# A change to a kernel

A Trainium2 kernel in raw Bass for eight cores. Each change is traced through the code before it is run; then its result is given, and at the end why.

## The inputs

From the reference program:

~~~python
D_MODEL = 1024
BATCH = 8
SEQ = 2048
DEPTH = 1
DEC_BATCH = 128
DEC_SEQ = 4
PAST_LEN = 16384
N_META = 16
MIX_WIDTH = D_MODEL
C_CONV = MIX_WIDTH // 2
C_POOL = MIX_WIDTH - C_CONV
CONV_WIDTH = 31
CONV_HIST = CONV_WIDTH - 1
POOL_WINDOWS = (2, 4, 8, 16)
N_POOL_GROUPS = len(POOL_WINDOWS)
POOL_GROUP = C_POOL // N_POOL_GROUPS
POOL_HIST = max(POOL_WINDOWS) - 1
D_IN = 2 * C_CONV + C_POOL
D_FF = ((8 * D_MODEL // 3 + 127) // 128) * 128
EPS = 1e-6
def setup_inputs(seed: int = 0) -> dict:
    key = jax.random.key(seed)
    ks = jax.random.split(key, 24)
    n = jax.random.normal
    f = jnp.float32
    def gain(k, shape):
        return 1.0 + 0.05 * n(k, shape, f)
    return {
        "x_prompt": n(ks[0], (BATCH, SEQ, D_MODEL), f),
        "x_sample": n(ks[1], (DEC_BATCH, DEC_SEQ, D_MODEL), f),
        "state_conv": 0.5 * n(ks[2], (DEPTH, DEC_BATCH, CONV_HIST, C_CONV), f),
        "state_pool": n(ks[3], (DEPTH, DEC_BATCH, POOL_HIST, C_POOL), f),
        "meta_tokens": n(ks[4], (N_META, D_MODEL), f),
        "norm_ffn1": gain(ks[5], (DEPTH, D_MODEL)),
        "w_ffn1_gate": n(ks[6], (DEPTH, D_MODEL, D_FF), f) * D_MODEL ** -0.5,
        "w_ffn1_up": n(ks[7], (DEPTH, D_MODEL, D_FF), f) * D_MODEL ** -0.5,
        "w_ffn1_down": n(ks[8], (DEPTH, D_FF, D_MODEL), f) * D_FF ** -0.5,
        "norm_mix": gain(ks[9], (DEPTH, D_MODEL)),
        "w_in": n(ks[10], (DEPTH, D_MODEL, D_IN), f) * D_MODEL ** -0.5,
        "b_in": 0.02 * n(ks[11], (DEPTH, D_IN), f),
        "w_dw": n(ks[12], (DEPTH, CONV_WIDTH, C_CONV), f) * CONV_WIDTH ** -0.5,
        "b_dw": 0.02 * n(ks[13], (DEPTH, C_CONV), f),
        "ln_conv_g": gain(ks[14], (DEPTH, C_CONV)),
        "ln_conv_b": 0.02 * n(ks[15], (DEPTH, C_CONV), f),
        "w_pool": n(ks[16], (DEPTH, N_POOL_GROUPS, POOL_GROUP, POOL_GROUP), f) * POOL_GROUP ** -0.5,
        "pool_scale": gain(ks[17], (DEPTH, C_POOL)),
        "w_out": n(ks[18], (DEPTH, MIX_WIDTH, D_MODEL), f) * MIX_WIDTH ** -0.5,
        "b_out": 0.02 * n(ks[19], (DEPTH, D_MODEL), f),
        "norm_ffn2": gain(ks[20], (DEPTH, D_MODEL)),
        "w_ffn2_gate": n(ks[21], (DEPTH, D_MODEL, D_FF), f) * D_MODEL ** -0.5,
        "w_ffn2_up": n(ks[22], (DEPTH, D_MODEL, D_FF), f) * D_MODEL ** -0.5,
        "w_ffn2_down": n(ks[23], (DEPTH, D_FF, D_MODEL), f) * D_FF ** -0.5,
        "norm_final": gain(jax.random.fold_in(key, 99), (D_MODEL,)),
    }
~~~

## The kernel

This version passes the check below. Parts that the changes do not touch are left out, as marked.

~~~python
import numpy as np
import concourse.bass as bass
import concourse.mybir as mybir
from contextlib import ExitStack
from concourse.bass_utils import run_bass_kernel_spmd
F32 = mybir.dt.float32
BF16 = mybir.dt.bfloat16
AF = mybir.ActivationFunctionType
ALU = mybir.AluOpType
D = 1024
KC = 8
DFF = 2816
JC = 22
CC = 512
NMETA = 16
SEQ = 2048
# ... lines 17 to 19 left out
ST = NSS * DSEQ
T = PT + ST
# ... lines 22 to 30 left out
BLOCKS = (tuple(range(0, 8)), tuple(range(8, 17)))
NB = 17
C_BIN, C_BDW, C_LNG, C_LNB, C_PSC, C_WDW = 0, 12, 16, 20, 24, 28
NCONST = C_WDW + CONV_W * 4
NW = 12
# ... lines 36 to 42 stand in the diff
CV = (1, 2)
LN_AT = (4, 3)
class Signal:
    def __init__(self, es, nc, name, events, step=1):
        self.s = es.enter_context(nc.semaphore(name))
        self.step = step
        self.value = {e: (i + 1) * step for i, e in enumerate(events)}
    def at(self, event):
        return self.value[event]
    def total(self):
        return len(self.value) * self.step
def rows_of(b):
    return min(128, T - b * 128)
def group_of(b):
    return 0 if b < 8 else 1
def local(b):
    return b * 128 - COL0[group_of(b)]
def segments(b):
    out = []
    c = b * 128
    end = c + rows_of(b)
    while c < end:
        if c < NMETA:
            e = min(end, NMETA)
            out.append(("meta", c, c - b * 128, e - c))
        elif c < PT:
            e = min(end, PT)
            out.append(("p", c - NMETA, c - b * 128, e - c))
        else:
            e = end
            out.append(("s", c - PT, c - b * 128, e - c))
        c = e
    return out
def blocks_in(G, t):
    c, n = TILES[G][t]
    return [b for b in BLOCKS[G] if local(b) < c + n and local(b) + rows_of(b) > c]
def halves(G):
    b0, b1 = BLOCKS[G][-2:]
    return [(b, i) for b in BLOCKS[G][:-2] for i in range(2)] + [(b0, 0), (b1, 0), (b0, 1), (b1, 1)]
def gu_order(f, G):
    nt = len(TILES[G])
    if (f, G) != (0, 1):
        return [(j, t) for t in range(nt) for j in (0, 1)] + [(j, t) for j in range(2, JC) for t in range(nt)]
    return [(j, t) for j in range(JC) for t in range(nt)]
# ... lines 87 to 93 left out
ALLJ = tuple(range(JC))
UNITS = (gu_units(0, 0, ALLJ) + gu_units(0, 1, (0,)) + z_units(0) + gu_units(0, 1, ALLJ[1:]) + z_units(1)
         + gu_units(1, 0, ALLJ) + gu_units(1, 1, ALLJ))
UNIT_NO = {u: n for n, u in enumerate(UNITS)}
# ... lines 98 to 105 left out
DSEQ_PE = (down_seq(0, 0) + cv_seq(0) + q_seq(0) + down_seq(0, 1) + cv_seq(1) + [("o", b, h) for b in BLOCKS[0] for h in range(2)]
           + q_seq(1) + down_seq(1, 0) + [("o", b, h) for b in BLOCKS[1] for h in range(2)] + down_seq(1, 1))
DNO = {x: n for n, x in enumerate(DSEQ_PE)}
# ... lines 109 to 112 left out
           + [("win", 1, c) for c in range(6)] + [("dg", 1, i) for i in range(CV[1])] + [("wout", 0, k) for k in range(OSL)] + [("gu", 1, 0, j) for j in ALLJ] + [("wd", 1, 0, k) for k in range(DSL)]
           + [("wout", 1, k) for k in range(OSL)] + [("gu", 1, 1, j) for j in ALLJ] + [("wd", 1, 1, k) for k in range(DSL)])
WNO = {w: n for n, w in enumerate(WEIGHTS)}
VISITS = ([("n1", b) for b in range(NB)] + [("d1", b) for b in range(NB)] + [("out", b) for b in BLOCKS[0]]
          + [("d2", b) for b in BLOCKS[0]] + [("out", b) for b in BLOCKS[1]] + [("d2", b) for b in BLOCKS[1]])
VNO = {v: n for n, v in enumerate(VISITS)}
NORMED = [v for v in VISITS if v[0] != "d2"]
XNO = {v: n for n, v in enumerate(NORMED)}
KIND = {"n1": 0, "d1": 1, "out": 2}
POOLED = PH + HMAX
def sg_users():
    users = []
    first = {}
    for u in UNITS:
        first[u] = len(users)
        if u[0] != "z":
            users.append(u)
        elif u[2] < 4:
# ... lines 131 to 133 left out
def build_program():
    nc = bass.Bass("TRN2", target_bir_lowering=False)
    def din(name, shape):
        return nc.dram_tensor(name, list(shape), F32, kind="ExternalInput").ap()
    def dout(name, shape):
        return nc.dram_tensor(name, list(shape), F32, kind="ExternalOutput").ap()
    xp = din("xp", (SEQ, D))
    xs = din("xs", (ST, D))
    meta = din("meta", (NMETA, D))
# ... lines 143 to 146 left out
    wgu = [din("wgu1", (JC, 128, WSLOT)), din("wgu2", (JC, 128, WSLOT))]
# ... lines 148 to 155 left out
    gains = {k: din(k, (128, D)) for k in ("g1", "gm", "g2", "gf", "bout")}
    yp = dout("yp", (SEQ, D))
    ys = dout("ys", (ST, D))
# ... lines 159 to 164 left out
    xr = nc.dram_tensor("xr", [T, D], F32).ap()
    es = ExitStack()
    def sb(name, shape, dt=F32):
        return es.enter_context(nc.sbuf_tensor("sb_" + name, list(shape), dt))
    def pst(name, shape, dt=F32):
        return es.enter_context(nc.psum_tensor(name, list(shape), dt))
    with es:
        ring = [sb(f"w{i}", (128, WSLOT), BF16) for i in range(NW)]
        hbuf = sb("h", (128, JC * HMAX), BF16)
        xT_t = [sb("xa", (128, KC * NG[0]), BF16), sb("xb", (128, KC * NG[1]), BF16)]
        stg = [sb(f"stg{i}", (128, D)) for i in range(NSTG)]
# ... lines 176 to 182 stand in the diff
        cbf_t = [sb(f"cbf{i}", (128, 512), BF16)[:, :] for i in range(2)]
        csq_t = [sb(f"csq{i}", (128, 512), BF16)[:, :] for i in range(2)]
        usext = sb("usext", (128, 4, NSS, CH + DSEQ), BF16)
        psext = sb("psext", (128, 4, NSS, PH + DSEQ))
        consts = sb("consts", (128, NCONST))
        hb = sb("hb", (128, 8))
        ident = sb("ident", (128, 128), BF16)
        ones_ln = sb("ones_ln", (128, 128), BF16)
        invc = sb("invc", (128, 4 * 16))
        epsc = sb("epsc", (128, 8))
        ident32 = sg_t[0][:, 0:128]
        wpool_b = sb("wpool_b", (128, 4, 128), BF16)
        ss = sb("ss", (128, len(VISITS)))
        sd = sb("sd", (128, len(VISITS)))
        rs = sb("rs", (128, len(VISITS)))
        dd16 = sb("dd16", (128, 16))
        utail = sb("utail", (128, 4, CH))
        usnew = sb("usnew", (128, 4, ST))
        ptail = sb("ptail", (128, 4, PH))
        psnew = sb("psnew", (128, 4, ST))
# ... lines 203 to 210 left out
        o = JC * HMAX // 2 - 6 * POOLED - 2 * NSS * (PH + DSEQ)
# ... lines 212 to 214 left out
        o += 2 * POOLED
        ssums_t = [h32[:, o + i * NSS * (PH + DSEQ):o + (i + 1) * NSS * (PH + DSEQ)].rearrange("p (s n) -> p s n", n=PH + DSEQ)
                   for i in range(2)]
        cnv = [xT[G][:, 0:KC:2, :] for G in range(2)]
        cbf_t += [sg_t[0][:, 0:256].bitcast(BF16), sg_t[0][:, 256:512].bitcast(BF16)]
        csq_t += [sg_t[2][:, 0:256].bitcast(BF16), sg_t[2][:, 256:512].bitcast(BF16)]
        ln_rstd, ln_mr = sg_t[1], sg_t[3]
        def cc(col):
            return consts[:, col:col + 1]
        def seqs(x):
            return x.rearrange("p (s i) -> p s i", i=DSEQ)
        def gu_w(n, a, kc):
            return ring[n % NW][:, (a * KC + kc) * 128:(a * KC + kc + 1) * 128]
        def flat_w(n0, flat):
# ... lines 229 to 236 left out
        def sig(name, events, step=1):
            return Signal(es, nc, name, events, step)
        d_const = sig("d_const", ["ident", "consts"], 16)
        d_invc = sig("d_invc", ["invc", "psext"], 16)
# ... lines 241 to 247 stand in the diff
        def out_pieces(v):
            if v[0] == "n1":
                return []
            if v[0] == "d2":
                return [x for x in segments(v[1]) if x[0] != "meta"]
            return [("r", v[1] * 128, 0, rows_of(v[1]))]
        d_x = [sig(f"d_x{i}", [(v, k) for n, v in enumerate(VISITS) if n % NSTG == i for k in range(len(pieces(v)))], 16) for i in range(NSTG)]
        d_st = [sig(f"d_st{i}", [(v, k) for n, v in enumerate(VISITS) if n % NSTG == i for k in range(len(out_pieces(v)))], 16)
                for i in range(NSTG)]
        d_old = sig("d_old", range(2), 16)
        d_new = sig("d_new", ["ncp", "npp", "ncs", "nps"], 16)
        pe_g = sig("pe_g", UNITS)
        pe_u = sig("pe_u", UNITS)
        pe_d = sig("pe_d", DSEQ_PE)
        pe_wd = sig("pe_wd", [("wd", 0, 0, k) for k in range(DSL - 1)] + [("wd", 0, 1, k) for k in range(DSL - 1)]
                    + [("wout", 0, k) for k in (0, 2)] + [("wd", 1, 0, k) for k in range(DSL - 1)] + [("wout", 1, k) for k in (0, 2)]
# ... lines 264 to 270 left out
        a_ss = sig("a_ss", VISITS)
        a_sd = sig("a_sd", VISITS)
# ... lines 273 to 282 left out
        v_rs = sig("v_rs", VISITS)
        v_xn = sig("v_xn", NORMED)
        x_steps = []
        for f, G in ((0, 0), (0, 1), (2, 0), (1, 0), (2, 1), (1, 1)):
            x_steps += [((f"d{f + 1}", b), i) for b, i in halves(G)] if f < 2 else [(("out", b), i) for b in BLOCKS[G] for i in range(2)]
        v_x = sig("v_x", x_steps)
        v_y = sig("v_y", [v for v in VISITS if v[0] == "d2"])
        conv_order = [(G, c, k) for G in range(2) for p in (0, 2) for k in range(4 * CV[G], CONV_W) for c in (p, p + 1)]
        v_cv = sig("v_cv", conv_order)
        v_hist = sig("v_hist", range(4))
        v_ut = sig("v_ut", range(4))
# ... lines 294 to 300 stand in the diff
            return d_w[n % NW].s, d_w[n % NW].at(n)
        def weight_used(n):
            w = WEIGHTS[n]
            if w[0] == "gu":
# ... lines 305 to 308 left out
                return pe_d.s, pe_d.at(cv_seq(w[1])[-1])
            if w in pe_wd.value:
                return pe_wd.s, pe_wd.at(w)
            if w[0] == "wd":
                return pe_d.s, pe_d.at(("d", w[1], BLOCKS[w[2]][-1], 1))
            return pe_d.s, pe_d.at(("o", BLOCKS[w[1]][-1], w[2] // 2))
        def x_landed(v):
            x = d_x[VNO[v] % NSTG]
            return x.s, x.at((v, len(pieces(v)) - 1))
        def stored(v):
            x = d_st[VNO[v] % NSTG]
# ... lines 320 to 325 stand in the diff
        @block.tensor
        def _(e):
            def free_pair(u):
                n = UNIT_NO[u]
                if n < 2:
                    return None, None
                was = UNITS[n - 2]
                if was[0] == "z":
                    return (a_g.s, a_g.at(was)), (a_b.s, a_b.at(was))
                return (a_g.s, a_g.at(was)), (v_un.s, v_un.at(was))
            def unit(u, w):
                kind, G, j, t = u
# ... lines 338 to 340 left out
                if j == 0:
                    k = "d1" if kind == "z" else norm_kind(kind)
# ... lines 343 to 360 left out
            def free_d(x):
                n = DNO[x]
                if n >= 2:
                    was = DSEQ_PE[n - 2]
                    if was[0] == "d":
                        e.wait_ge(v_x.s, v_x.at(((f"d{was[1] + 1}", was[2]), was[3])))
                    elif was[0] == "o":
                        e.wait_ge(v_x.s, v_x.at((("out", was[1]), was[2])))
                    elif was[0] == "q":
                        e.wait_ge(a_q.s, a_q.at(was))
                    else:
                        e.wait_ge(a_cv.s, a_cv.at(was))
            def down(f, b, half):
                G = group_of(b)
                rows = rows_of(b)
                c0 = local(b)
                n0 = WNO["wd", f, G, 0]
                t_of = [t for t, (tc, n) in enumerate(TILES[G]) if tc < c0 + rows][-1]
                x = ("d", f, b, half)
                free_d(x)
                for j in range(JC):
                    flat = half * JC + j
                    if half == 0:
                        e.wait_ge(v_un.s, v_un.at((f"f{f}", G, j, t_of)))
                    if b == BLOCKS[G][0] and flat % 4 == 0:
                        e.wait_ge(*weight_landed(n0 + flat // 4))
                    ins = e.matmul(psd[DNO[x] % 2][0:rows, :], lhsT=h[:, j, c0:c0 + rows], rhs=flat_w(n0, flat), start=(j == 0), stop=(j == JC - 1))
                    if b == BLOCKS[G][-1] and flat % 4 == 3 and flat // 4 < DSL - 1:
                        ins.then_inc(pe_wd.s, 1)
                ins.then_inc(pe_d.s, 1)
            def conv(G):
# ... lines 392 to 395 left out
                if G == 1:
                    e.wait_ge(v_hist.s, v_hist.at(3))
                    e.wait_ge(d_cast.s, d_cast.total())
                for c in range(4):
                    for t, (c0, N) in enumerate(TILES[G]):
# ... lines 401 to 413 left out
            def out(b):
                G = group_of(b)
                rows = rows_of(b)
                c0 = local(b)
                n0 = WNO["wout", G, 0]
                if b == BLOCKS[G][0]:
                    e.wait_ge(a_q.s, a_q.at(q_seq(G)[-1]))
                t_of = [t for t, (tc, n) in enumerate(TILES[G]) if tc < c0 + rows][-1]
                e.wait_ge(a_c.s, a_c.at((G, t_of, 3)))
                for half in range(2):
                    x = ("o", b, half)
                    free_d(x)
                    for k in range(KC):
                        flat = half * KC + k
                        if b == BLOCKS[G][0] and flat % 4 == 0:
                            e.wait_ge(*weight_landed(n0 + flat // 4))
                        lhs = cnv[G][:, k, c0:c0 + rows] if k < 4 else qbuf[:, k - 4, c0:c0 + rows]
                        ins = e.matmul(psd[DNO[x] % 2][0:rows, :], lhsT=lhs, rhs=flat_w(n0, flat), start=(k == 0), stop=(k == KC - 1))
                        if b == BLOCKS[G][-1] and k == 3:
                            ins.then_inc(pe_wd.s, 1)
                    ins.then_inc(pe_d.s, 1)
            def transpose(v):
                n = XNO[v]
                rows = rows_of(v[1])
                e.wait_ge(v_xn.s, v_xn.at(v))
                if n >= 2:
                    e.wait_ge(a_t.s, a_t.at(NORMED[n - 2]))
                for kc in range(KC):
                    ins = e.transpose(out=pst_t[n % 2][:, kc, 0:rows], in_=xn_t[n % NXN][0:rows, kc * 128:(kc + 1) * 128], identity=ident[0:rows, 0:rows])
# ... lines 443 to 449 left out
            def ln_stats(G, t):
# ... lines 451 to 453 left out
                elif t >= 2:
# ... lines 455 to 460 left out
            def down_phase(f, G):
                g = ln_group(f, G)
                done = []
                for b, half in halves(G):
# ... lines 465 to 468 left out
                    if f == 0 and len(done) >= 2 and b < BLOCKS[G][-1]:
                        transpose(("d1", done[-2]))
                    t = len(done) - 1 - LN_AT[g] if g is not None else -1
                    if g is not None and 0 <= t < len(TILES[g]):
                        ln_stats(g, t)
            e.wait_ge(v_const.s, v_const.total())
            for b in range(4):
                transpose(("n1", b))
            for j, t in gu_order(0, 0):
                if (j, t) == (0, 1):
                    for b in range(4, 8):
                        transpose(("n1", b))
                gate_up(0, 0, j, t)
                if t == 1 and 4 <= j < 13:
                    transpose(("n1", 4 + j))
            down_phase(0, 0)
            for t in range(3):
                gate_up(0, 1, 0, t)
                if t != 1:
                    transpose(("d1", 6 + t // 2))
# ... lines 489 to 492 left out
            for j, t in gu_order(0, 1)[3:]:
                gate_up(0, 1, j, t)
                if j >= 8 and qs:
                    q(*qs.pop(0)[1:])
            down_phase(0, 1)
            for _, _, c, t in z_units(1):
                unit(("z", 1, c, t), ("win", 1, c))
                if c < 2 and t == 0:
                    transpose(("d1", 15 + c))
            conv(1)
            for i, b in enumerate(BLOCKS[0]):
# ... lines 504 to 507 left out
            for j, t in gu_order(1, 0):
# ... lines 509 to 511 left out
                if j >= 8 and qs:
                    q(*qs.pop(0)[1:])
            down_phase(1, 0)
            for i, b in enumerate(BLOCKS[1]):
# ... lines 516 to 524 left out
        def _(e):
# ... lines 526 to 530 left out
            def silu(f, G, j, t):
                u = (f"f{f}", G, j, t)
                N = TILES[G][t][1]
                dst = sg_free(u, 0)
                e.wait_ge(pe_g.s, pe_g.at(u))
                e.activation(out=dst[:, 0:N], in_=psg[UNIT_NO[u] % 2][:, 0:N], func=AF.Silu).then_inc(a_g.s, 1)
            def z(G, c, t):
# ... lines 538 to 548 left out
                for i, (bank, ready, done) in enumerate(((psg, pe_g, a_g), (psu, pe_u, a_b))):
# ... lines 550 to 554 left out
                    ins.then_inc(done.s, 1)
            def deviation(v):
                n = VNO[v]
                rows = rows_of(v[1])
                if v[0] == "n1":
# ... lines 560 to 565 stand in the diff
                e.activation(out=junk[0:rows, :], in_=stage(v)[0:rows, :], func=AF.Square, accum_out=ss[0:rows, n:n + 1]).then_inc(a_ss.s, 1)
                e.wait_ge(a_ss.s, a_ss.at(v))
                e.activation(out=sd[0:rows, n:n + 1], in_=ss[0:rows, n:n + 1], func=AF.Sqrt, scale=1.0 / D, bias=epsc[0:rows, 0:1]).then_inc(a_sd.s, 1)
            def evacuate(v):
                b = v[1]
                rows = rows_of(b)
                e.wait_ge(pe_t.s, pe_t.at(v))
                e.activation(out=xT[group_of(b)][:, :, local(b):local(b) + rows], in_=pst_t[XNO[v] % 2][:, :, 0:rows], func=AF.Copy).then_inc(a_t.s, 1)
# ... lines 574 to 578 left out
            def conv(G):
                for c in range(4):
                    for t, (c0, N) in enumerate(TILES[G]):
# ... lines 582 to 609 left out
            def ln_first(i):
                if i == 3:
                    ln_copies(0, 0)
                elif i == 4:
# ... lines 614 to 616 left out
                elif i == 5:
                    ln_mean(0, 1)
                elif i == 6:
                    ln_std(0, 1)
                elif i == 7:
                    ln_out(0, 0)
                elif i == 8:
                    ln_out(0, 1)
            def ln_second(i):
                if i == 2:
                    ln_copies(1, 0)
                elif i == 3:
# ... lines 629 to 631 left out
                elif i == 4:
                    ln_mean(1, 1)
                    ln_copies(1, 2)
                elif i == 5:
                    ln_std(1, 1)
                    ln_out(1, 0)
                    ln_mean(1, 2)
# ... lines 639 to 646 stand in the diff
                    if (f, G) == (0, 1):
                        ln_first(i)
                    if (f, G) == (1, 0):
                        ln_second(i)
            e.dma_start(out=ident32[:, :], in_=ident_d[:, :]).then_inc(d_const.s, 16)
            e.dma_start(out=consts[:, :], in_=consts_d[:, :]).then_inc(d_const.s, 16)
            e.wait_ge(v_const.s, v_const.at(0))
            e.activation(out=sd[:, len(VISITS) - 1:], in_=epsc[:, 0:1], func=AF.Sqrt)
            for b in range(4):
                deviation(("n1", b))
            for b in range(4):
                evacuate(("n1", b))
                deviation(("n1", b + 4))
            e.wait_ge(d_const.s, d_const.total())
            for j, t in gu_order(0, 0):
                silu(0, 0, j, t)
                if (j, t) == (0, 0):
                    for b in range(4, 8):
                        evacuate(("n1", b))
                if t == 0 and 3 <= j < 12:
                    deviation(("n1", 5 + j))
                if t == 1 and 4 <= j < 13:
                    evacuate(("n1", 4 + j))
            down_phase(0, 0)
            for t in range(3):
                silu(0, 1, 0, t)
                if t != 1:
                    evacuate(("d1", 6 + t // 2))
            e.wait_ge(v_hb.s, v_hb.at(0))
            for _, _, c, t in z_units(0):
# ... lines 677 to 679 left out
            for j, t in gu_order(0, 1)[3:]:
                silu(0, 1, j, t)
                if j >= 8 and qs:
                    q(*qs.pop(0)[1:])
            down_phase(0, 1)
            e.wait_ge(d_invc.s, d_invc.total())
            for _, _, c, t in z_units(1):
                z(1, c, t)
                if c < 2 and t == 0:
                    evacuate(("d1", 15 + c))
            conv(1)
            for i, b in enumerate(BLOCKS[0]):
# ... lines 692 to 695 left out
            for j, t in gu_order(1, 0):
                silu(1, 0, j, t)
                if j < 2 and t == 0:
                    evacuate(("out", 6 + j))
                if j >= 8 and qs:
# ... lines 701 to 706 stand in the diff
                if i == 1:
                    ln_out(1, 2)
            for j, t in gu_order(1, 1):
                silu(1, 1, j, t)
# ... lines 711 to 714 left out
        def _(e):
# ... lines 716 to 723 left out
            def inverse(v):
                n = VNO[v]
                rows = rows_of(v[1])
                e.wait_ge(a_sd.s, a_sd.at(v))
                e.reciprocal(out=rs[0:rows, n:n + 1], in_=sd[0:rows, n:n + 1]).then_inc(v_rs.s, 1)
                e.wait_ge(v_rs.s, v_rs.at(v))
            def normalise(v):
                n = VNO[v]
                rows = rows_of(v[1])
                inverse(v)
                gain = {"n1": gb1, "d1": gb2, "out": gb1}[v[0]]
                e.scalar_tensor_tensor(out=xn_t[XNO[v] % NXN][0:rows, :], in0=stage(v)[0:rows, :], scalar=rs[0:rows, n:n + 1], in1=gain[0:rows, :],
                                       op0=ALU.mult, op1=ALU.mult).then_inc(v_xn.s, 1)
            def residual(v, i, x, scale):
                rows = rows_of(v[1])
# ... lines 739 to 746 stand in the diff
                u = ("z", G, c, t)
                c0, N = TILES[G][t]
                Np = min(N, NP[G] - c0)
                th, ah = sg_t[SG_FIRST[u] % NSG], sg_t[(SG_FIRST[u] + 1) % NSG]
                e.wait_ge(a_g.s, a_g.at(u))
                e.wait_ge(a_b.s, a_b.at(u))
                ins = e.scalar_tensor_tensor(out=ubuf[:, c, CH + c0:CH + c0 + Np], in0=th[:, 0:Np], scalar=1.0, in1=ah[:, 0:Np], op0=ALU.add, op1=ALU.mult)
                if N > Np:
                    e.scalar_tensor_tensor(out=usext[:, c, :, CH:CH + DSEQ], in0=seqs(th[:, Np:N]), scalar=1.0, in1=seqs(ah[:, Np:N]), op0=ALU.add, op1=ALU.mult)
                    e.scalar_tensor_tensor(out=usnew[:, c, :], in0=th[:, Np:N], scalar=1.0, in1=ah[:, Np:N], op0=ALU.add, op1=ALU.mult)
                    ins = e.scalar_tensor_tensor(out=utail[:, c, :], in0=th[:, Np - CH:Np], scalar=1.0, in1=ah[:, Np - CH:Np], op0=ALU.add, op1=ALU.mult)
                ins.then_inc(v_un.s, 1)
            def conv(count):
                for _ in range(min(count, len(pending["conv"]))):
                    G, c, k = pending["conv"].pop(0)
# ... lines 762 to 767 left out
                    ins = e.scalar_tensor_tensor(out=acc, in0=ubuf[:, c, k:k + Np], scalar=cc(C_WDW + k * 4 + c), in1=acc, op0=ALU.mult, op1=ALU.add)
                    if G == 1:
                        acc = seqs(c32[G][:, c, Np:NG[G]])
                        ins = e.scalar_tensor_tensor(out=acc, in0=usext[:, c, :, k:k + DSEQ], scalar=cc(C_WDW + k * 4 + c), in1=acc, op0=ALU.mult, op1=ALU.add)
# ... lines 772 to 775 left out
            def pooled(G, g):
                w = WINS[g]
                Np = NP[G]
                src = sums_t[g % 2]
                e.wait_ge(g_sum.s, g_sum.at((G, g, "p", g)))
                ins = e.scalar_tensor_tensor(out=qbuf[:, g, 0:Np], in0=src[:, PH:PH + Np], scalar=1.0 / w, in1=pext[:, g, PH:PH + Np], op0=ALU.mult, op1=ALU.subtract)
                if G == 0:
                    ins.then_inc(v_d16.s, 1)
                    e.tensor_tensor(out=dd16[:, 0:16], in0=src[:, PH:PH + 16], in1=invc[:, g * 16:(g + 1) * 16], op=ALU.mult).then_inc(v_d16.s, 1)
# ... lines 785 to 793 left out
            def ln_var(G, t):
                N = TILES[G][t][1]
                e.wait_ge(a_mean.s, a_mean.at((G, t)))
                e.scalar_tensor_tensor(out=ln_rstd[:, 0:N], in0=psu[t % 2][:, 0:N], scalar=EPS, in1=ln_rstd[:, 0:N], op0=ALU.add, op1=ALU.subtract).then_inc(v_ln.s, 1)
# ... lines 798 to 803 left out
            def ln_scale(G, t):
                c0, N = TILES[G][t]
                x = c32[G][:, :, c0:c0 + N]
                e.wait_ge(v_ln.s, v_ln.at((G, t, 2)))
                e.tensor_tensor(out=x, in0=x, in1=ln_rstd[:, 0:N].unsqueeze(1).broadcast_to([128, 4, N]), op=ALU.mult).then_inc(v_ln.s, 1)
            def ln_shift(G, t):
                c0, N = TILES[G][t]
                x = c32[G][:, :, c0:c0 + N]
                e.wait_ge(v_ln.s, v_ln.at((G, t, 3)))
                e.tensor_tensor(out=x, in0=x, in1=ln_mr[:, 0:N].unsqueeze(1).broadcast_to([128, 4, N]), op=ALU.subtract).then_inc(v_ln.s, 1)
            def beside_first(n):
                if n < 8:
                    conv(3 - n % 2)
                if n == 7:
                    conv(len(pending["conv"]))
                    history()
                elif n == 10:
                    ln_var(0, 0)
                elif n == 11:
                    ln_inverse(0, 0)
                elif n == 12:
                    ln_scale(0, 0)
                elif n == 13:
                    ln_var(0, 1)
                    ln_shift(0, 0)
                elif n == 14:
                    ln_inverse(0, 1)
                elif n == 15:
                    ln_scale(0, 1)
                elif n == 16:
                    ln_shift(0, 1)
            def beside_second(n):
                if n < 6:
                    conv(3 if n < 5 else len(pending["conv"]))
                elif n == 8:
                    ln_var(1, 0)
                elif n == 9:
                    ln_inverse(1, 0)
                elif n == 10:
                    ln_scale(1, 0)
                elif n == 11:
                    ln_var(1, 1)
                    ln_shift(1, 0)
                elif n == 12:
                    ln_inverse(1, 1)
                elif n == 13:
                    ln_scale(1, 1)
                elif n == 14:
                    ln_var(1, 2)
                    ln_shift(1, 1)
                elif n == 15:
                    ln_inverse(1, 2)
            def down_phase(f, G):
# ... lines 857 to 870 stand in the diff
                inverse(v)
                x = stage(v)[0:rows, :]
                e.scalar_tensor_tensor(out=x, in0=x, scalar=rs[0:rows, n:n + 1], in1=gb2[0:rows, :], op0=ALU.mult, op1=ALU.mult).then_inc(v_y.s, 1)
            e.memset(epsc[:, :], EPS).then_inc(v_const.s, 1)
            e.memset(ones_ln[:, :], 1.0 / CC).then_inc(v_const.s, 1)
            e.memset(ubuf[:, :, 0:CH], 0.0).then_inc(v_const.s, 1)
            e.wait_ge(d_const.s, d_const.total())
# ... lines 878 to 880 left out
            for b in range(8):
                normalise(("n1", b))
            for j, t in gu_order(0, 0):
                hidden(0, 0, j, t)
                if t == 0 and 3 <= j < 12:
                    normalise(("n1", 5 + j))
# ... lines 887 to 893 left out
            e.wait_ge(d_invc.s, d_invc.total())
            pending["conv"] = [x for x in conv_order if x[0] == 0]
            for i, (j, t) in enumerate(gu_order(0, 1)[3:]):
# ... lines 897 to 902 left out
            e.wait_ge(d_cast.s, d_cast.total())
            for _, _, c, t in z_units(1):
                if c < 4:
                    z(1, c, t)
# ... lines 907 to 917 stand in the diff
                    pooled(1, (2, 5, 9, 14).index(i))
                else:
# ... lines 920 to 934 stand in the diff
        @block.gpsimd
        def _(e):
            sent = {"n": 0}
            def cast_load(count=1):
                for _ in range(count):
                    n = sent["n"]
                    if n >= len(WEIGHTS):
                        return
                    sent["n"] = n + 1
                    if n >= NW:
                        e.wait_ge(*weight_used(n - NW))
# ... lines 946 to 959 stand in the diff
                if G == 0:
                    e.memset(pext[:, :, 0:PH], 0.0).then_inc(g_hist.s, 1)
                else:
                    e.tensor_copy(out=pext[:, :, 0:PH], in_=ptail[:, :, :]).then_inc(g_hist.s, 1)
                e.wait_ge(g_hist.s, g_hist.at(G))
            def sums(G, g):
                L = PH + NP[G]
                if g:
                    e.wait_ge(v_dd.s, v_dd.at((G, g - 1)))
                src = pext[:, g, 0:L]
                for i in range(g + 1):
# ... lines 971 to 974 left out
                    dst = sums_t[i % 2]
                    e.tensor_tensor(out=dst[:, lo:L], in0=src[:, lo:L], in1=src[:, lo - step:L - step], op=ALU.add).then_inc(g_sum.s, 1)
                    src = dst[:, 0:L]
                if G == 1:
                    src = psext[:, g, :, :]
                    for i in range(g + 1):
# ... lines 981 to 984 left out
                        dst = ssums_t[i % 2]
                        e.tensor_tensor(out=dst[:, :, lo:], in0=src[:, :, lo:], in1=src[:, :, lo - step:PH + DSEQ - step], op=ALU.add).then_inc(g_sum.s, 1)
                        src = dst
            e.wait_ge(*x_landed(("n1", 1)))
            cast_load(2)
            e.wait_ge(a_sd.s, a_sd.at(("n1", 7)))
            cast_load(NW - 2)
# ... lines 992 to 998 stand in the diff
            for b in BLOCKS[0][-2:]:
                add_bias(b)
            cast_load(1 + 6 + CV[0])
            history(0)
            for g in range(3):
                sums(0, g)
            cast_load(3)
# ... lines 1006 to 1012 stand in the diff
            cast_load(CV[1] + OSL)
            sums(1, 1)
            cast_load(2)
            sums(1, 2)
# ... lines 1017 to 1033 stand in the diff
                    if was[0] != "n1":
# ... lines 1035 to 1085 stand in the diff
_CACHE = {}
def _consts_array(inp):
    c = np.zeros((128, NCONST), np.float32)
    def put(col, vec):
        v = np.asarray(vec, np.float32).reshape(-1, 128)
# ... lines 1091 to 1127 left out
def kernel(**inp):
# ... lines 1129 to 1135 left out
    shared = {
        "wgu1": _gu_layout(w1g, w1u, list(range(JC)), list(range(JC))),
        "wgu2": _gu_layout(w2g, w2u, list(range(JC)), list(range(JC))),
# ... lines 1139 to 1148 left out
    for k, x in (("g1", inp["norm_ffn1"][0]), ("gm", inp["norm_mix"][0]), ("g2", inp["norm_ffn2"][0]), ("gf", inp["norm_final"]),
                 ("bout", inp["b_out"][0])):
        shared[k] = np.ascontiguousarray(np.broadcast_to(np.asarray(x, np.float32), (128, D)))
    invc = np.zeros((128, 64), np.float32)
    for g, w in enumerate(WINS):
# ... lines 1154 to 1156 left out
    for c in range(8):
# ... lines 1158 to 1161 left out
        m["xs"] = np.ascontiguousarray(inp["x_sample"][c * NSS:(c + 1) * NSS].reshape(ST, D), np.float32)
# ... lines 1163 to 1167 left out
    res = run_bass_kernel_spmd(nc, in_maps, core_ids=list(range(8)))
    rs = res.results
    _CACHE["last"] = rs
    y_prompt = np.stack([rs[c]["yp"] for c in range(8)], 0)
    y_sample = np.concatenate([rs[c]["ys"].reshape(NSS, DSEQ, D) for c in range(8)], 0)
# ... lines 1173 to 1180 left out
~~~

## The check

Each version is built for the chip and then run in the instruction-level simulator with its race detector on. The run must end, and the outputs must be finite and agree with the reference within bounds. A version can fail by a data race, a semaphore race, a deadlock, NaN or inf, wrong values, a read of memory that it has not written, or a refusal by the build. The simulator fills memory that was never written with NaN and refuses most reads of bytes that still belong to an earlier tile.

## Change 1, to the kernel above

~~~diff
--- before.py
+++ after.py
@@ -36,7 +36,8 @@
 WSLOT = 2048
 DSL = 11
 OSL = 4
-NSTG = 4
+NSTG = 5
+NBO = 4
 NXN = 3
 NSG = 4
 HMAX = 1104
@@ -176,7 +177,6 @@
         xn_t = [sb(f"xn{i}", (128, D), BF16) for i in range(NXN)]
         gb1 = sb("gb1", (128, D))
         gb2 = sb("gb2", (128, D))
-        bob = sb("bob", (128, D))
         ubuf = sb("u", (128, 4, CH + HMAX), BF16)
         qbuf = sb("q", (128, 4, HMAX), BF16)
         sg_t = [sb(f"sg{i}", (128, 512)) for i in range(NSG)]
@@ -241,7 +241,7 @@
         d_cast = sig("d_cast", ["usext", "wpool"], 16)
         d_gb1 = sig("d_gb1", ["g1", "g2"], 16)
         d_gb2 = sig("d_gb2", ["gm", "gf"], 16)
-        d_bout = sig("d_bout", ["bout"], 16)
+        d_bo = [sig(f"d_bo{i}", range(i, NB, NBO), 16) for i in range(NBO)]
         d_w = [sig(f"d_w{i}", [n for n in range(len(WEIGHTS)) if n % NW == i], 16) for i in range(NW)]
         def pieces(v):
             return segments(v[1]) if v[0] in ("n1", "d1") else [("r", v[1] * 128, 0, rows_of(v[1]))]
@@ -294,7 +294,6 @@
         v_d16 = sig("v_d16", [(g, i) for g in range(4) for i in range(2)])
         v_dd = sig("v_dd", [(G, g) for G in range(2) for g in range(4)])
         v_ln = sig("v_ln", [(G, t, i) for G, t in ln_tiles for i in range(5)])
-        g_b = sig("g_b", [("d1", b) for b in BLOCKS[0]] + [("out", b) for b in BLOCKS[1]])
         g_hist = sig("g_hist", range(2))
         g_sum = sig("g_sum", [(G, g, k, i) for G in range(2) for g in range(4) for k in (("p", "s") if G else ("p",)) for i in range(g + 1)])
         def weight_landed(n):
@@ -320,6 +319,10 @@
             return x.s, x.at((v, len(out_pieces(v)) - 1))
         def stage(v):
             return stg[VNO[v] % NSTG]
+        def store(e, v):
+            for k, (kind, r0, p0, nr) in enumerate(out_pieces(v)):
+                dst = {"p": yp, "s": ys, "r": xr}[kind]
+                e.dma_start(out=dst[r0:r0 + nr, :], in_=stage(v)[p0:p0 + nr, :]).then_inc(d_st[VNO[v] % NSTG].s, 16)
         def norm_kind(f):
             return "n1" if f == "f0" else "out"
         block = es.enter_context(nc.Block())
@@ -560,6 +563,8 @@
                     e.wait_ge(*x_landed(v))
                 else:
                     e.wait_ge(v_x.s, v_x.at((v, 1)))
+                    if v[0] != "d2":
+                        store(e, v)
                 junk = xn_t[XNO[v] % NXN] if v in XNO else xn_t[n % NXN]
                 if v in XNO and XNO[v] >= NXN:
                     e.wait_ge(pe_t.s, pe_t.at(NORMED[XNO[v] - NXN]))
@@ -639,8 +644,13 @@
                 elif i == 6:
                     ln_std(1, 2)
                     ln_out(1, 1)
+            def store_y(b):
+                e.wait_ge(v_y.s, v_y.at(("d2", b)))
+                store(e, ("d2", b))
             def down_phase(f, G):
                 for i, b in enumerate(BLOCKS[G]):
+                    if (f, G) == (1, 0) and i:
+                        store_y(b - 1)
                     deviation((f"d{f + 1}", b))
                     if f == 0 and 1 <= i < len(BLOCKS[G]) - 1:
                         evacuate(("d1", b - 1))
@@ -701,6 +711,8 @@
                     q(*qs.pop(0)[1:])
             down_phase(1, 0)
             for i, b in enumerate(BLOCKS[1]):
+                if i == 0:
+                    store_y(BLOCKS[0][-1])
                 deviation(("out", b))
                 if i >= 2:
                     evacuate(("out", b - 2))
@@ -739,8 +751,6 @@
                 part = stage(v)[0:rows, i * 512:(i + 1) * 512]
                 if i == 0:
                     e.wait_ge(*x_landed(v))
-                    if v[0] == "out" and v in g_b.value:
-                        e.wait_ge(g_b.s, g_b.at(v))
                 e.wait_ge(pe_d.s, pe_d.at(x))
                 e.scalar_tensor_tensor(out=part, in0=psd[DNO[x] % 2][0:rows, :], scalar=scale, in1=part, op0=ALU.mult, op1=ALU.add).then_inc(v_x.s, 1)
             def z(G, c, t):
@@ -857,14 +867,26 @@
                 for n, (b, i) in enumerate(halves(G)):
                     v = (f"d{f + 1}", b)
                     residual(v, i, ("d", f, b, i), 0.5)
+                    if (f, G) == (0, 1):
+                        beside_first(n)
+                    if (f, G) == (1, 0):
+                        beside_second(n)
                     if i == 1 and f == 0:
                         normalise(v)
                     if i == 1 and f == 1:
                         finish(v)
-                    if (f, G) == (0, 1):
-                        beside_first(n)
-                    if (f, G) == (1, 0):
-                        beside_second(n)
+            def out_phase(G):
+                for i, b in enumerate(BLOCKS[G]):
+                    v = ("out", b)
+                    residual(v, 0, ("o", b, 0), 1.0)
+                    if i:
+                        normalise(("out", b - 1))
+                    residual(v, 1, ("o", b, 1), 1.0)
+                    if G == 1 and i == 0:
+                        ln_scale(1, 2)
+                    elif G == 1 and i == 1:
+                        ln_shift(1, 2)
+                normalise(v)
             def finish(v):
                 n = VNO[v]
                 rows = rows_of(v[1])
@@ -907,11 +929,7 @@
             pending["conv"] = [x for x in conv_order if x[0] == 1]
             conv(4)
             e.wait_ge(d_gb1.s, d_gb1.at("g2"))
-            for b in BLOCKS[0]:
-                v = ("out", b)
-                residual(v, 0, ("o", b, 0), 1.0)
-                residual(v, 1, ("o", b, 1), 1.0)
-                normalise(v)
+            out_phase(0)
             for i, (j, t) in enumerate(gu_order(1, 0)):
                 hidden(1, 0, j, t)
                 if i in (2, 5, 9, 14):
@@ -920,15 +938,7 @@
                     conv(1 if i % 5 == 4 else 2)
             e.wait_ge(d_gb2.s, d_gb2.at("gf"))
             down_phase(1, 0)
-            for i, b in enumerate(BLOCKS[1]):
-                v = ("out", b)
-                residual(v, 0, ("o", b, 0), 1.0)
-                residual(v, 1, ("o", b, 1), 1.0)
-                normalise(v)
-                if i == 0:
-                    ln_scale(1, 2)
-                elif i == 1:
-                    ln_shift(1, 2)
+            out_phase(1)
             for j, t in gu_order(1, 1):
                 hidden(1, 1, j, t)
             down_phase(1, 1)
@@ -946,14 +956,11 @@
                     e.dma_start(out=ring[n % NW][:, :], in_=w_src(n), max_dma_last_dim=8192).then_inc(d_w[n % NW].s, 16)
             def add_bias(b):
                 rows = rows_of(b)
-                if group_of(b) == 0:
-                    v = ("d1", b)
-                    e.wait_ge(v_xn.s, v_xn.at(v))
-                else:
-                    v = ("out", b)
-                    e.wait_ge(*x_landed(v))
-                x = stage(v)[0:rows, :]
-                e.tensor_tensor(out=x, in0=x, in1=bob[0:rows, :], op=ALU.add).then_inc(g_b.s, 1)
+                bo = d_bo[b % NBO]
+                e.wait_ge(*stored(("d1", b)))
+                if b >= NBO:
+                    e.wait_ge(bo.s, bo.at(b - NBO))
+                e.dma_start(out=xr[b * 128:b * 128 + rows, :], in_=gains["bout"][0:rows, :], accum_op=ALU.add, max_dma_last_dim=4096).then_inc(bo.s, 16)
             def history(G):
                 for done in (a_g, a_b):
                     e.wait_ge(done.s, done.at(z_units(G)[-1]))
@@ -992,7 +999,6 @@
             e.dma_start(out=usext[:, :, :, :].rearrange("p c s n -> p (c s n)"), in_=sconv_t[:, :], max_dma_last_dim=8192).then_inc(d_cast.s, 16)
             e.dma_start(out=wpool_b[:, :, :].rearrange("p g n -> p (g n)"), in_=wpool[:, :]).then_inc(d_cast.s, 16)
             cast_load(JC)
-            e.wait_ge(d_bout.s, d_bout.total())
             for b in BLOCKS[0][:-2]:
                 add_bias(b)
             cast_load(DSL)
@@ -1006,7 +1012,11 @@
             sums(0, 3)
             cast_load(JC - 4)
             cast_load(DSL)
+            for b in BLOCKS[1][:-2]:
+                add_bias(b)
             cast_load(6)
+            for b in BLOCKS[1][-2:]:
+                add_bias(b)
             e.wait_ge(d_invc.s, d_invc.total())
             history(1)
             sums(1, 0)
@@ -1017,17 +1027,10 @@
             cast_load(2)
             sums(1, 3)
             cast_load(JC - 4)
-            cast_load(3)
-            for i, b in enumerate(BLOCKS[1]):
-                add_bias(b)
-                if i % 2 or i > 5:
-                    cast_load()
             cast_load(len(WEIGHTS))
         @block.sync
         def _(e):
             def load(n):
-                if n >= len(VISITS):
-                    return
                 v = VISITS[n]
                 if n >= NSTG:
                     was = VISITS[n - NSTG]
@@ -1035,51 +1038,45 @@
                         e.wait_ge(*stored(was))
                     if was in XNO:
                         e.wait_ge(v_xn.s, v_xn.at(was))
-                if v[0] in ("out", "d2"):
-                    e.wait_ge(*stored(("d1" if v[0] == "out" else "out", v[1])))
+                if v[0] == "out":
+                    bo = d_bo[v[1] % NBO]
+                    e.wait_ge(bo.s, bo.at(v[1]))
+                elif v[0] == "d2":
+                    e.wait_ge(*stored(("out", v[1])))
                 for k, (kind, r0, p0, nr) in enumerate(pieces(v)):
                     src = {"meta": meta, "p": xp, "s": xs, "r": xr}[kind]
-                    e.dma_start(out=stg[n % NSTG][p0:p0 + nr, :], in_=src[r0:r0 + nr, :]).then_inc(d_x[n % NSTG].s, 16)
-            def store(n):
-                v = VISITS[n]
-                if v[0] == "n1":
-                    return
-                if v in g_b.value and v[0] == "d1":
-                    e.wait_ge(g_b.s, g_b.at(v))
-                elif v[0] == "d2":
-                    e.wait_ge(v_y.s, v_y.at(v))
-                else:
-                    e.wait_ge(v_x.s, v_x.at((v, 1)))
-                for k, (kind, r0, p0, nr) in enumerate(out_pieces(v)):
-                    dst = {"p": yp, "s": ys, "r": xr}[kind]
-                    e.dma_start(out=dst[r0:r0 + nr, :], in_=stg[n % NSTG][p0:p0 + nr, :]).then_inc(d_st[n % NSTG].s, 16)
+                    e.dma_start(out=stage(v)[p0:p0 + nr, :], in_=src[r0:r0 + nr, :]).then_inc(d_x[n % NSTG].s, 16)
+            def store_last(b):
+                e.wait_ge(v_y.s, v_y.at(("d2", b)))
+                store(e, ("d2", b))
             load(0)
             e.dma_start(out=gb1[:, :], in_=gains["g1"][:, :]).then_inc(d_gb1.s, 16)
-            load(1)
-            load(2)
-            load(3)
-            for n, v in enumerate(VISITS):
-                if n == 10:
+            last = list(BLOCKS[1])
+            for n in range(1, len(VISITS)):
+                v = VISITS[n]
+                if n >= NSTG and VISITS[n - NSTG] == ("d2", last[0]):
+                    store_last(last.pop(0))
+                load(n)
+                if v == ("n1", 13):
                     e.dma_start(out=gb2[:, :], in_=gains["gm"][:, :]).then_inc(d_gb2.s, 16)
-                    e.dma_start(out=bob[:, :], in_=gains["bout"][:, :]).then_inc(d_bout.s, 16)
                     e.dma_start(out=invc[:, :], in_=invc_d[:, :]).then_inc(d_invc.s, 16)
                     e.dma_start(out=psext[:, :, :, :].rearrange("p g s n -> p (g s n)"), in_=spool_t[:, :]).then_inc(d_invc.s, 16)
                     e.dma_start(out=ncs_old[:, :], in_=sconv[:, DSEQ * CC:CH * CC]).then_inc(d_old.s, 16)
                     e.dma_start(out=nps_old[:, :], in_=spool[:, DSEQ * CC:PH * CC]).then_inc(d_old.s, 16)
-                if v == ("d1", 1):
+                if v == ("d1", 4):
                     e.wait_ge(v_xn.s, v_xn.at(("n1", NB - 1)))
                     e.dma_start(out=gb1[:, :], in_=gains["g2"][:, :]).then_inc(d_gb1.s, 16)
-                if v == ("out", 4):
+                if v == ("d2", 0):
                     e.wait_ge(v_xn.s, v_xn.at(("d1", NB - 1)))
                     e.dma_start(out=gb2[:, :], in_=gains["gf"][:, :]).then_inc(d_gb2.s, 16)
-                store(n)
-                load(n + NSTG)
             e.wait_ge(v_un.s, v_un.at(("z", 1, 3, 2)))
             e.dma_start(out=ncp[:, :], in_=utail[:, :, :].rearrange("p c n -> p (c n)")).then_inc(d_new.s, 16)
             e.dma_start(out=ncs_new[:, :], in_=usnew[:, :, :].rearrange("p c n -> p (c n)")).then_inc(d_new.s, 16)
             e.wait_ge(v_dd.s, v_dd.at((1, 3)))
             e.dma_start(out=npp[:, :], in_=ptail[:, :, :].rearrange("p c n -> p (c n)")).then_inc(d_new.s, 16)
             e.dma_start(out=nps_new[:, :], in_=psnew[:, :, :].rearrange("p c n -> p (c n)")).then_inc(d_new.s, 16)
+            for b in last:
+                store_last(b)
             for x in (*d_st, d_old, d_new):
                 e.wait_ge(x.s, x.total())
     return nc
~~~

### Trace

1. Hunks in order:
- `NSTG` goes 4 to 5, and `NBO = 4` is new.
- `bob` is dropped.
- `d_bout` becomes four `d_bo` semaphores; `g_b` is dropped.
- `store(e, v)` becomes a shared helper.
- Scalar `deviation` now issues the d1/out stores. `store_y` sends d2 of group 0 from the scalar queue.
- `residual` loses its `g_b` wait.
- `down_phase` on vector runs `beside_*` before `normalise`/`finish`.
- `out_phase` normalises one block late.
- `add_bias` becomes an accumulating DMA into `xr`.
- Group 1 bias calls move earlier.
- The sync queue now does loads and the last d2 stores.

2. Space. One `stg` tile is 1024 fp32, or 4096 bytes per partition, and `bob` was the same. Net growth is zero. Semaphores: `d_x` and `d_st` gain one each, `d_bo` brings four, `d_bout` and `g_b` go, so plus four. Nothing printed approaches the 256 on the core, of which some are reserved.

3. Legality of the accumulate: `e.dma_start(out=xr[...], in_=gains["bout"][0:rows, :], accum_op=ALU.add, ...)`. It is fp32 DRAM to fp32 DRAM, issued from gpsimd, with no cast. The Trainium skill's DMA page ties accumulation to the software queue, which this uses. Rows are 1024 elements, under the 2048 it gives for the inline unit. `gains` contains `"bout"`, already (128, D). No destination element is named twice in one DMA. Legal.

4. Can another access meet the read-modify-write of `xr`? The same page warns that nothing holds the bytes in between. For block b, the writer before is the d1 store, and `e.wait_ge(*stored(("d1", b)))` covers it. The reader after is load `("out", b)`, which waits `bo.at(v[1])`. The later out store follows that load through `x_landed`, `v_x` and scalar's wait on `v_x.at((v, 1))`. The d2 load waits `stored(("out", ...))`. All four accesses are chained.

5. Can two biases share one `d_bo` count? Block 0 gives `d_bo[0]`=16. Block 4 first waits `bo.at(0)`, then raises it to 32; block 16 waits `bo.at(12)`=64 and raises it to 80. Only one is in flight per semaphore.

6. Arithmetic. Before, group 0 had bias added in the stage after `normalise(("d1", b))`, and group 1 after the out load. Now both get it in `xr` before the out load. The d1 norm still sees unbiased data, and each block is covered once: 0-5, 6-7, 8-14, 15-16.

7. Stage slots. Visits are n1 0-16, d1 17-33, out 34-41, d2 42-49, out 50-58, d2 59-67. Load 5 waits `v_xn` of n1 0. Load 34 (out 0) reuses slot 4 of visit 29 (d1 12), waiting its store and its `v_xn`. Load 50 (out 8) reuses visit 45 (d2 3), waiting its store. `v_xn` follows `a_sd`, so the Square read is covered too. `v_y` follows `a_sd` through `inverse`, so a d2 store completion covers that read. No engine write to the stage remains between a d1/out store and the reload, since the in-place bias is gone. On `d_st`, the next store of a slot comes only after its reload, which waited for the previous one; two queues feeding a semaphore never overlap on it.

8. Sync's last part. `last` starts as 8..16. At n=64, `VISITS[59]` is d2 8, so `store_last(8)` runs before `load(64)`. Loads 60-63 have already been issued, so vector is not starved. n=67 stores d2 11. The tail stores 12..16. Blocks 15 and 16, whose halves interleave, have loads 66 and 67, needing only d2 10 and 11. `last[0]` always exists in the loop.

9. Does `store_y` deadlock scalar? In `(1, 0)`, i=1 waits `v_y` of d2 0; finish(0) needs only deviation(0), already done. Load 47 (d2 5) needs d2 0 stored, which happens at i=1. Load 49 (d2 7) needs d2 2 stored, at i=3. The last is `store_y(7)` ahead of deviation(out 8); load 54 (out 12) needs it, load 50 does not.

10. Reordering beside second, middle trips. n=9 is (4,1): `ln_inverse(1, 0)` precedes finish(4), depending on scalar's i=3 work, which needs only v_x of block 3 and the variance from n=8. The i=3 lines are partly left out. n=11 is (5,1): `ln_var(1, 1)` needs `ln_mean(1, 1)` at scalar i=4, after `store_y(3)` (finish at n=7) and deviation(4) (v_x at n=9). n=14 is (6,1): `ln_var(1, 2)` needs i=5, after `store_y(4)` and deviation(5), both served by n≤11. n=15 is (7,1): `ln_inverse(1, 2)` needs `ln_std(1, 2)` at i=6, after `store_y(5)`, deviation(6) and the variance of n=14. None needs the `finish` now behind it.

11. Beside first. n=11 runs `ln_inverse(0, 0)` before normalise of the sixth block; scalar's i=4 evacuates the fourth block, normalised at n=7. n=13 needs `ln_mean(0, 1)` at i=5, after deviation of the sixth (v_x at n=11) and evacuation of the fifth (normalised at n=9). n=14 needs i=6, evacuating the sixth, normalised at n=11. n=16 `ln_shift(0, 1)` waits on vector's own count. Order holds.

12. `out_phase`: can the late `normalise(b-1)` stall PE? It stands after `residual(b, 0)`, which needs PE's out(b) first half. A PE transpose of b-1 before out(b) would cycle. Those PE lines are left out; scalar prints `if i >= 2: evacuate(("out", b - 2))` for group 1, and j<2 of `gu_order(1, 0)` evacuates 6 and 7, matching a two-block lag. With that lag, transpose(b-2) needs normalise(b-2), which stands behind residual(b-1, 0). `deviation(b)` waits `pe_t` of b-3, which also guards `xn_t[... % 3]`. `ln_scale(1, 2)` and `ln_shift(1, 2)` keep their order in `v_ln`, and `ln_out(1, 2)` at i=1 needs nothing later.

13. Gpsimd progress. The casts before `add_bias(8)` total 2+10+22+11+8+3+18+11 = 85, if CV[0]=1. Weight 84 reuses the slot of weight 72, at the end of the group 1 first down phase by the printed list. So d1 8..14 are stored by scalar there or shortly after, without needing weights beyond 84. `win` and `wout` of that stretch are already sent. Six casts later, d1 15 and 16 are stored as well. Load 50 asks for block 8 much later. No cycle.

14. Gain reloads. `g2` is issued at d1 4 after waiting `v_xn` of n1 16; `gf` at d2 0 after `v_xn` of d1 16. Each waits for the old gain's last reader and precedes the consumer's wait.

15. Weighing: no fault on printed lines. The riskiest new access is the accumulate into `xr`, closed by the `stored(("d1", b))` wait before it and the `bo.at(v[1])` wait after it. The remaining doubt is the unseen PE transpose lag. The forecast is a pass.

Verdict before the run: it passes the check (chance of passing: 86 in 100).

### Result

The version passed the check. It also gave the right result on a Trainium2 chip.

## Why change 1 passed

A near version deadlocked:

~~~text
DeadlockException: Deadlock detected!
simulate(): machine quiescent with 5 timeline(s) still parked — deadlock:
  Core 0: SP waits for an instruction of its own.
  Core 0: SP is stuck at I-12328 (EventSemaphore, just before kernel.py:1057): d_st4 (Sem127) is 96 and must be >= 112. SP I-12347 (DMACopy, kernel.py:330) would add 16, but comes 19 instructions after this wait, on the same engine; 1 more instruction would add to it.
[cut]
~~~

From that version to this one (the hunks that bear on the fault; 12 others are left out):

~~~diff
--- before.py
+++ after.py
@@ -119,7 +120,5 @@
 NORMED = [v for v in VISITS if v[0] != "d2"]
 XNO = {v: n for n, v in enumerate(NORMED)}
-FIFTH = VNO["d1", 12]
-STG_OF = [n % NSTG if n < FIFTH else ([NSTG] + [(FIFTH + i) % NSTG for i in range(NSTG)])[(n - FIFTH) % (NSTG + 1)] for n in range(len(VISITS))]
-STG_WAS = [max([m for m in range(n) if STG_OF[m] == STG_OF[n]], default=None) for n in range(len(VISITS))]
+KIND = {"n1": 0, "d1": 1, "out": 2}
 POOLED = PH + HMAX
 def sg_users():
@@ -1042,28 +1033,28 @@
             def load(n):
                 v = VISITS[n]
-                if STG_WAS[n] is not None:
-                    was = VISITS[STG_WAS[n]]
-                    if out_pieces(was):
+                if n >= NSTG:
+                    was = VISITS[n - NSTG]
+                    if was[0] != "n1":
                         e.wait_ge(*stored(was))
                     if was in XNO:
                         e.wait_ge(v_xn.s, v_xn.at(was))
-                elif n == FIFTH:
-                    e.wait_ge(g_b.s, g_b.total())
-                back = {"d1": "n1", "out": "d1", "d2": "out"}
-                if pieces(v)[0][0] == "r":
-                    e.wait_ge(*stored((back[v[0]], v[1])))
+                if v[0] == "out":
+                    bo = d_bo[v[1] % NBO]
+                    e.wait_ge(bo.s, bo.at(v[1]))
+                elif v[0] == "d2":
+                    e.wait_ge(*stored(("out", v[1])))
                 for k, (kind, r0, p0, nr) in enumerate(pieces(v)):
                     src = {"meta": meta, "p": xp, "s": xs, "r": xr}[kind]
-                    e.dma_start(out=stage(v)[p0:p0 + nr, :], in_=src[r0:r0 + nr, :]).then_inc(d_x[STG_OF[n]].s, 16)
-            def store_first(b):
-                v = ("d1", b)
-                e.wait_ge(g_b.s, g_b.at(v))
-                store(e, v)
+                    e.dma_start(out=stage(v)[p0:p0 + nr, :], in_=src[r0:r0 + nr, :]).then_inc(d_x[n % NSTG].s, 16)
+            def store_last(b):
+                e.wait_ge(v_y.s, v_y.at(("d2", b)))
+                store(e, ("d2", b))
             load(0)
             e.dma_start(out=gb1[:, :], in_=gains["g1"][:, :]).then_inc(d_gb1.s, 16)
+            last = list(BLOCKS[1])
             for n in range(1, len(VISITS)):
                 v = VISITS[n]
-                if n >= NSTG and VISITS[n - NSTG] in g_b.value and VISITS[n - NSTG][0] == "d1":
-                    store_first(VISITS[n - NSTG][1])
+                if n >= NSTG and VISITS[n - NSTG] == ("d2", last[0]):
+                    store_last(last.pop(0))
                 load(n)
                 if v == ("n1", 13):
@@ -1087,7 +1076,6 @@
             e.dma_start(out=npp[:, :], in_=ptail[:, :, :].rearrange("p c n -> p (c n)")).then_inc(d_new.s, 16)
             e.dma_start(out=nps_new[:, :], in_=psnew[:, :, :].rearrange("p c n -> p (c n)")).then_inc(d_new.s, 16)
-            for b in BLOCKS[1]:
-                e.wait_ge(v_y.s, v_y.at(("d2", b)))
-                store(e, ("d2", b))
+            for b in last:
+                store_last(b)
             for x in (*d_st, d_old, d_new):
                 e.wait_ge(x.s, x.total())
~~~

The place most exposed is the sync queue, which issues the last d2 stores and also the loads that wait for them. The line that keeps it right is `if n >= NSTG and VISITS[n - NSTG] == ("d2", last[0]): store_last(last.pop(0))`, placed before `load(n)`. At n = 64 the reused stage was visit 59, d2 8; that store is issued first. Loads 65, 66 and 67 get d2 9, 10 and 11 the same way, and d2 12 to 16 follow at the tail.

The near version stored all of `BLOCKS[1]` in the tail, after every load. With `NSTG` still 4, the value that fits the counts of `d_st4` in the message, its `STG_OF` gives stage 4 to visits 29, 34, 39, 44, 49, 54, 59 and 64. The first six stores give 6 × 16 = 96; the seventh, d2 8, gives 112. Load 64 waits for that 112 on SP, while the store stands later on SP: "SP waits for an instruction of its own", value 96, needed 112, adder 19 instructions later. The one further adder is d2 13, visit 64.

The rule comes from the code and the message: a queue cannot pass its own wait to reach the increment. The original kernel called `store(n)` just before `load(n + NSTG)`. The version also gave the right result on the chip.

The trace in hindsight. The forecast was right. Step 8 decided it: it put `store_last(8)` before `load(64)` and reached the order whose absence deadlocked the near version, though step 15 named the `xr` accumulate as the riskiest access.

One false detail, step 10: i=3 "needs only v_x of block 3 and the variance". Scalar also runs `store_y(2)` there, which waits `v_y` of d2 2, finished at n = 5; the conclusion stands.

Steps 10 to 12 rested partly on left-out scalar and PE lines, step 12 on a guessed transpose lag, and step 13 on a partly printed weight list. The pass settles those doubts about deadlock for the simulator, and the chip run found no harm.

To carry over. When stores move between queues, check for each load that reuses a stage which queue issues the store it waits for; if it is the same queue, the store must stand earlier in program order.
